# A change to a kernel

A Trainium2 kernel in raw Bass. Each change is traced through the code before it is run; then its result is given, and at the end why.

## The inputs

From the reference program:

~~~python
D_MODEL = 1024
BATCH = 1
SEQ = 256
DEPTH = 1
D_MIX = D_MODEL
HEAD_DIM = 64
G_WIDTH = D_MIX // 4
R_WIDTH = 3 * D_MIX // 8
M_WIDTH = D_MIX - G_WIDTH - R_WIDTH
G_HEADS = G_WIDTH // HEAD_DIM
R_HEADS = R_WIDTH // HEAD_DIM
M_HEADS = M_WIDTH // HEAD_DIM
CHUNK = 128
W_LORA = 64
A_LORA = 64
G_LORA = 128
CONV_K = 3
G_PROJ = 2 * G_WIDTH
R_PROJ = 3 * R_WIDTH + W_LORA + A_LORA + G_LORA
M_PROJ = 4 * M_WIDTH + 4 * M_HEADS
P_IN = G_PROJ + R_PROJ + M_PROJ
N_EXPERTS = 32
TOP_K = 4
D_FF = D_MODEL
SWIGLU_LIMIT = 7.0
SWIGLU_ALPHA = 1.702
MOE_BLOCK = 256
LN_EPS = 1e-5
RWKV_GN_EPS = 64e-5
DEEPNORM_ALPHA = (2 * DEPTH) ** 0.25
DEEPNORM_BETA = (8 * DEPTH) ** -0.25
kernel_name = 'hybrid_gmlp_rwkv7_mlstm_moe_encoder'
~~~

The reference program's inputs, by name, type and shape:

~~~text
x: float32 [1, 256, 1024]
w_in: float32 [1, 1024, 3480]
gmlp_ln_g: float32 [1, 256]
gmlp_ln_b: float32 [1, 256]
gmlp_ws: float32 [1, 4, 128, 128]
gmlp_bs: float32 [1, 4, 128]
rwkv_mu: float32 [1, 2, 1408]
rwkv_w0: float32 [1, 2, 384]
rwkv_w2: float32 [1, 2, 64, 384]
rwkv_a0: float32 [1, 2, 384]
rwkv_a2: float32 [1, 2, 64, 384]
rwkv_g2: float32 [1, 128, 384]
rwkv_k_k: float32 [1, 384]
rwkv_k_a: float32 [1, 384]
rwkv_r_k: float32 [1, 6, 64]
rwkv_ln_g: float32 [1, 384]
rwkv_ln_b: float32 [1, 384]
mlstm_conv_w: float32 [1, 3, 768]
mlstm_conv_b: float32 [1, 768]
mlstm_gate_b: float32 [1, 24]
mlstm_ln_g: float32 [1, 384]
w_out: float32 [1, 1024, 1024]
ln1_g: float32 [1, 1024]
ln1_b: float32 [1, 1024]
router_w: float32 [1, 1024, 32]
router_b: float32 [1, 32]
exp_w1: float32 [1, 32, 1024, 2048]
exp_b1: float32 [1, 32, 2048]
exp_w2: float32 [1, 32, 1024, 1024]
exp_b2: float32 [1, 32, 1024]
ln2_g: float32 [1, 1024]
ln2_b: float32 [1, 1024]
~~~

## The kernel

This version passes the check below. Parts that the changes do not touch are left out, as marked.

~~~python
import numpy as np
import concourse.bass as bass
from concourse import mybir
from contextlib import ExitStack
P = 128
D = 1024
S = 256
KD = D // P
NCH = S // P
HD = 64
RH = 6
RW = RH * HD
NP = RH // 2
GW = 256
NE = 32
# ... lines 16 to 32 left out
ALPHA = 2.0 ** 0.25
# ... lines 34 to 53 left out
        before = (row < col) if d == 0 else (row > col)
# ... lines 55 to 82 left out
OUT_ORDER = ((0, 1), (5, 6), (2, 3), (7, 4))
TOK_TILES = [(p, c) for p in "FGH" for c in range(NCH)]
def encoder_kernel(nc, t, out, dbg=None):
# ... lines 86 to 91 left out
    with ctx:
# ... lines 93 to 98 left out
        bank = [ctx.enter_context(nc.psum_tensor(f"bank{i}", [P, 512], f32)) for i in range(8)]
# ... lines 100 to 122 left out
        def pview(b, o, *shape):
            n = int(np.prod(shape))
            a = bank[b][:, o:o + n]
            names = "abcd"[:len(shape)]
            if len(shape) == 1:
                return a
            return a.rearrange(f"p ({' '.join(names)}) -> p {' '.join(names)}",
                               **{k: v for k, v in zip(names[1:], shape[1:])})
# ... lines 131 to 133 left out
        x_tok = view(carve(2048), NCH, D)
        o_xT = carve(2048)
        xT = view(o_xT, KD, S)
# ... lines 137 to 163 left out
        top[0] = o_even + SLOT + KD * NE + NE + 2 * KD - NP * S
# ... lines 165 to 226 left out
        wout = [rview(h, 0, KD, 512) for h in range(2)]
        top[0] = o_even + SLOT
        assert o_cst == o_xT + SLOT
        LN_GAP = 2 * F - (2 * KD * NE + KD * NE + NE + 2 * KD + 2 * NE + D)
        rw = view(carve(KD * NE), KD, NE)
        rb = view(carve(NE), NE)
        lncol = view(carve(2 * KD), 2, KD)
        rwg = view(carve(2 * KD * NE), 2, KD, NE)
# ... lines 235 to 239 left out
        mr = view(carve(NCH * 8), NCH, 8)
        mlg = view(carve(NCH * NE), NCH, NE)
        mcum = view(carve(NCH * NE), NCH, NE)
        msk = view(carve(NCH * NE), NCH, NE)
        gates = view(carve(NCH * NE), NCH, NE)
        al_id = view(carve(P), P)
        o_fixed = o_even + SLOT
        assert top[0] <= o_fixed + 4 * D
        top[0] = o_fixed + 5 * D
        fixed_w1 = view(o_fixed, 2, 2 * F)
        fixed_w2 = view(o_fixed + 4 * D, 1, D)
        posm = view(carve(NCH * (NE * MAXPASS + 1)), NCH, NE * MAXPASS + 1)
        gatex = view(carve(NCH * (NE * MAXPASS + 1)), NCH, NE * MAXPASS + 1)
        small = view(carve(32), 32)
        bias = view(carve(F), F)
        lnraw = kst[:, C_TRI0:C_TRI0 + P]
        hot = view(carve(NE * MAXPASS + 1), NE * MAXPASS + 1)
        sel = view(carve(NCH * SLOTS), NCH, SLOTS)
        esel = view(carve(SLOTS), SLOTS)
        all_gT = (kst[:, C_ONES:C_ONES + P], hot[:, 0:P])
        gsel = view(carve(NCH * P), NCH, P)
        o_xs = carve(512)
        xs = view(o_xs, 4, P)
        ur = view(o_xs, 512)
        gT = view(carve(S), S)
        hr = view(carve(512), 512)
        sg = xsr = view(carve(512), 512)
        o_hT = carve(512)
# ... lines 268 to 273 stand in the diff
        BUF = ((False, o_even), (True, 4), (True, 5), (True, 2), (True, 3), (False, POOLN - 2 * SLOT), (False, o_cst),
               (True, 0), (True, 1), (False, o_xT))
        def buffer(b, *shape):
            in_ring, o = BUF[b]
            return rview(o, 0, *shape) if in_ring else view(o, *shape)
        w1b = [buffer(b, 2, 2 * F) for b in range(NBUF)]
        w2b = [buffer(b, 4, D) for b in range(NBUF)]
        lne = buffer(5, 2, 2, D)[:, 0]
        read_order = [(e, q) for e in range(NE - 2) for q in range(6)]
        read_order += [(e, q) for e in (NE - 2, NE - 1) for q in range(4)]
        read_order += [(e, q) for e in (NE - 2, NE - 1) for q in (4, 5)]
        stream = [r for r in read_order if r not in ((FIXED_E, 0), KEPT)]
        nth = {r: n for n, r in enumerate(stream)}
        assert len(stream) == NBUF * LOADS
        ident = kst[:, C_ID:C_ID + P]
        tri0 = kst[:, C_TRI0:C_TRI0 + P]
        ones = kst[:, C_ONES:C_ONES + P]
        iota = kst[:, C_IOTA:C_IOTA + P]
        def scan_const(o, n):
            return cst[:, o - NKEEP:o - NKEEP + n]
        bones = scan_const(C_BONE, P)
        hsel = scan_const(C_HSEL, 2)
        def mask_nq(d):
            return scan_const(C_MASK2 + 3 * P * d, 256)
        def mask_mp(d):
            return scan_const(C_MASK2 + 3 * P * d + P, 256)
        def tri(d, inclusive):
            return scan_const(C_MASK2 + 3 * P * d + P * inclusive, P)
# ... lines 302 to 340 left out
        s_y = sem("residual_sum_ready")
# ... lines 342 to 401 left out
        s_mix = sem("out_proj_done")
        s_x1 = sem("x1_ready")
        s_x1t = sem("residual_sum_transposed")
        s_x1e = sem("residual_sumT_evacuated")
        s_lg = sem("logits_done")
# ... lines 407 to 472 left out
        def _(sp):
            def load_piece(p):
                _, n, slot = PIECES[p]
                sp.dma_start(rview(slot, 0, KD * n), t["w_in_" + p]).then_inc(s_piece[p], 16)
            x_T = t["x_T"].rearrange("p (k s) -> p k s", k=KD)
            sp.dma_start(xT[:, 0:4], x_T[:, 0:4]).then_inc(s_xT[0], 16)
            _, n, slot = PIECES["C"]
            sp.dma_start(rview(slot, 0, KD * P), t["w_in_C"][:, 0:KD * P]).then_inc(s_first, 16)
            sp.dma_start(xT[:, 4:8], x_T[:, 4:8]).then_inc(s_xT[1], 16)
            sp.dma_start(rview(slot, KD * P, KD * (n - P)), t["w_in_C"][:, KD * P:]).then_inc(s_piece["C"], 16)
# ... lines 483 to 488 left out
            sp.dma_start(x_tok, x_d).then_inc(s_late, 16)
# ... lines 490 to 499 left out
            sp.dma_start(wout[0], w_out[:, :, 0:512]).then_inc(s_wout, 16)
            sp.wait_ge(s_proj, NT + 6)
            sp.dma_start(wout[1], w_out[:, :, 512:1024]).then_inc(s_wout, 16)
# ... lines 503 to 545 left out
                        load(loop_from + j, FIRST + g * GROUP + (NBUF + j) // 6, (NBUF + j) % 6)
                for n in range(loop_from + per * rounds, len(stream)):
                    written_out(n)
            sp.wait_ge(s_ops, NP)
            load(0, 0, 0)
            sp.dma_start(rw, t["router_w"][0].rearrange("(k p) e -> p k e", p=P)).then_inc(s_rw, 16)
            sp.dma_start(rb, row_bc(t["router_b"][0])).then_inc(s_rw, 16)
            sp.dma_start(lncol, t["ln1_cols"].rearrange("p (a k) -> p a k", a=2)).then_inc(s_rw, 16)
            sp.wait_ge(s_grow, 2)
            sp.dma_start(rows_d, row1[0:RH].rearrange("p d t -> p (d t)")).then_inc(s_mrow, 16)
            sp.wait_ge(s_mrow, 16)
            row = rows_d[1:RH].rearrange("h n -> (h n)")
            sp.dma_start(rowb[:, 1:RH].rearrange("p h d t -> p (h d t)"), row_bc(row)).then_inc(s_mb[1], 16)
            sp.wait_ge(s_o, NP - 1)
            load(1, 0, 1)
            sp.wait_ge(s_arg, RH)
            load(2, 0, 2)
            sp.wait_ge(s_o, NP)
            load(3, 0, 3)
            sp.wait_ge(s_ot, NP)
            load(4, 0, 4)
            sp.wait_ge(s_grp, 7)
            sp.dma_start(lnr, ln_rows[:, 0:2]).then_inc(s_late, 16)
            for g in range(2):
                sp.dma_start(bias[NE * g:NE * g + NE], t["exp_b1"][0][:, F * g:F * g + F]).then_inc(s_bias, 16)
            for g in (2, 3):
                sp.dma_start(bias[NE * g:NE * g + NE], t["exp_b2"][0]).then_inc(s_bias, 16)
            load(5, 0, 5)
# ... lines 574 to 582 stand in the diff
            sp.dma_start(fixed_w1[:, 0:1], ew1[FIXED_E][0][:, 0:1]).then_inc(s_fixed, 16)
            sp.wait_ge(s_x1, NCH)
            sp.dma_start(w1b[9][:, 1], ew1[1][3][:, 1]).then_inc(s_buf[9], 16)
            sp.wait_ge(s_rexp, 1)
            sp.wait_ge(s_moe, 2)
            sp.wait_ge(s_gath, 1)
            sp.dma_start(fixed_w1[:, 1:2], ew1[FIXED_E][0][:, 1:2]).then_inc(s_fixed, 16)
            sp.wait_ge(s_pos, 1)
            rows4 = t["ln_rows"][0, 2 * D:4 * D].rearrange("(a q n) -> a q n", a=4, q=4)
            for i in range(4):
                sp.dma_start(lnraw[32 * i:32 * i + 4], rows4[i]).then_inc(s_late2, 16)
            weight_stream(0, 1)
            npass = sp.value_load(npass_i[0:1, 0:1], min_val=1, max_val=MAXPASS)
            with sp.If(npass > 1):
                with sp.Fori(1, npass) as p:
                    sp.wait_ge(s_w2, p * (2 * NE))
                    for n in range(NBUF):
                        load(n, *stream[n])
                    weight_stream(p * NE, p * 2 + 1)
            for n in range(4):
                if n < 3:
                    sp.wait_ge(s_fin, n + 1)
                else:
                    sp.wait_ge(s_finp, 1)
                c, cols = n // 2, slice(512 * (n % 2), 512 * (n % 2) + 512)
                sp.dma_start(out_d[:, c, cols], x_tok[:, c, cols]).then_inc(s_out, 16)
            sp.wait_ge(s_out, 16 * 4)
        @block.scalar
        def _(act):
# ... lines 612 to 619 left out
            def base_of(i):
# ... lines 621 to 624 left out
                if i < NR:
# ... lines 626 to 629 left out
                    A(base[:, i % 2], bank[i % 4][:, 0:S], ACT.Copy, scale=own[:, m:m + 1]).then_inc(s_base, 1)
# ... lines 631 to 663 left out
            A(vtok[:, 0], bank[4][:, 0:RW], ACT.Copy)
            A(vtok[:, 1], bank[5][:, 0:RW], ACT.Copy).then_inc(s_vev, 1)
# ... lines 666 to 668 left out
            A(gate_r[:, 0], bank[6][:, 0:RW], ACT.Copy)
            A(gate_r[:, 1], bank[7][:, 0:RW], ACT.Copy).then_inc(s_vev, 1)
# ... lines 671 to 678 left out
            def key_scales(pt):
# ... lines 680 to 682 left out
                A(b["rrk"], rT[:, pt], ACT.Copy, scale=par("rk", pt))
                A(b["kka"], kT[:, pt], ACT.Copy, scale=par("ka", pt)).then_inc(s_ksc, 1)
# ... lines 685 to 691 left out
            def token_values(j):
                act.wait_ge(s_proj, NT + j + 1)
                A(mv[:, j, :, 0:HD], bank[(NT + j) % 4][:, 0:RW].rearrange("p (h e) -> p h e", h=RH),
                  ACT.Copy).then_inc(s_base, 1)
            def out_gates(j):
# ... lines 697 to 699 left out
                A(gt[:, j - 2], b[:, RW:RW + 24], ACT.Copy).then_inc(s_base, 1)
# ... lines 701 to 737 left out
            def turned_in(pt, n, d):
                act.wait_ge(s_xn, 2 * NL * pt + 2 * n + d + 1)
                y = pview(1 + 4 * d, 0, 4, P)
                if n < NL - 1:
                    A(by_late(ym[:, d], d, n + 1), split(y, d, n + 1), ACT.Copy).then_inc(s_xup, 1)
                else:
                    A(ym[:, d], y, ACT.Copy).then_inc(s_xup, 1)
            def identities():
                for d in range(2):
                    A(ym[:, d], ident.unsqueeze(1).broadcast_to([P, 4, P]), ACT.Copy).then_inc(s_yid, 1)
            act.wait_ge(s_ops, NP - 1)
            identities()
            for pt in range(NP):
                for n in range(1, NL):
# ... lines 752 to 754 left out
                    for d in range(2):
                        act.wait_ge(s_tt, 12 * pt + 2 * n + d - 1)
                        A(tT[:, d], pview(4 * d + 2, 0, 2, P), ACT.Copy).then_inc(s_tev, 1)
                        if n == 2:
                            A(bktok[:, d], pview(4 * d + 2, 256, 2, P), ACT.Copy).then_inc(s_bkev, 1)
# ... lines 760 to 772 left out
                for step in range(2):
                    for d in range(2):
                        c = d if step == 0 else 1 - d
                        act.wait_ge(s_w, 4 * pt + 2 * step + d + 1)
                        A(wbuf[:, d, c::2], pview(4 * d, 0, 2, HD), ACT.Copy).then_inc(s_wev, 1)
                    if step == 0:
                        factors(2 * pt + 1)
                    for d in range(2):
                        c = d if step == 0 else 1 - d
                        act.wait_ge(s_u, 4 * pt + 2 * step + d + 1)
                        A(ubuf[:, d, c::2], pview(4 * d + 2, 256, 4, HD)[:, c::2], ACT.Copy).then_inc(s_uev, 1)
                    if step == 0:
                        for d in range(2):
                            act.wait_ge(s_h, 2 * pt + d + 1)
                            for h in range(2):
                                hp = slice(HD * h, HD * h + HD)
                                last = A(hst[hp, d, hp], bank[4 * d][hp, 0:HD], ACT.Copy, scale=gam[hp, pt, d:d + 1])
                            last.then_inc(s_hev, 1)
                act.wait_ge(s_o, pt + 1)
                A(oT, pview(3, 0, NCH, P), ACT.Copy).then_inc(s_oTe, 1)
                if pt < NP - 1:
                    identities()
            for g in range(3):
                act.wait_ge(s_gT, g + 1)
                A(xT[:, 2 * g:2 * g + 2, :], pview(g, 0, 2, S), ACT.Copy).then_inc(s_gTe, 1)
            inv_root("m")
            inv_root("r")
            act.wait_ge(s_gT, 4)
            A(xT[:, 6:8, :], pview(3, 0, 2, S), ACT.Copy).then_inc(s_gTe, 1)
            def wide_root(n):
                act.wait_ge(s_var2, n)
                v = mvar[:, (n - 1) % 2, 1:2]
                achain[0] += 1
                A(v, v, ACT.Ln).then_inc(s_ach, 1)
                act.wait_ge(s_ach, achain[0])
                A(v, v, ACT.Exp, scale=-0.5).then_inc(s_std2, 1)
            def turned_back(n):
                act.wait_ge(s_x1t, n + 1)
# ... lines 811 to 818 stand in the diff
                last = A(gates[:, c], lg[:, c], ACT.Exp, bias=small[:, c:c + 1])
            last.then_inc(s_rexp, 1)
            nc.scalar.preload_act_table_set("sigmoid_and_others")
            act.wait_ge(s_moe, 1)
            def gate_sigmoid(it):
                act.wait_ge(s_hg, it + 1)
                A(sg, hr, ACT.Sigmoid, scale=1.702).then_inc(s_hs, 1)
            def token_rows(it, older=None):
                act.wait_ge(s_gath, it + 1)
                if older is not None:
                    act.wait_ge(s_hm, older * 2 + 2)
                for h in range(2):
                    A(xsr[:, 256 * h:256 * h + 256], bank[7][:, 256 * h:256 * h + 256], ACT.Copy).then_inc(s_xsr, 1)
            def gate_turned(it, b):
                act.wait_ge(s_gts, it + 1)
                A(gT, bank[b][:, 0:S], ACT.Copy).then_inc(s_gtev, 1)
            def all_gates_turned(p):
                act.wait_ge(s_gpt, p + 1)
                for c in range(NCH):
                    last = A(all_gT[c][2 * NE:], bank[7][2 * NE:, P * c:P * c + P], ACT.Copy, scale=small[2 * NE:, 13:14])
                last.then_inc(s_gpe, 1)
            def hidden_turned(it, dst, b):
                act.wait_ge(s_htr, it + 1)
                A(dst, pview(b, 0, 4, P), ACT.Copy).then_inc(s_htev, 1)
            def tokens(it, after=None):
                act.wait_ge(s_gtr2, it + 1)
                if after is not None:
                    act.wait_ge(s_ht, after + 1)
                for h in range(2):
                    A(xs[:, 2 * h:2 * h + 2], pview(6, 256 * h, 2, P), ACT.Copy).then_inc(s_xs, 1)
            def expert_out(it, b):
                act.wait_ge(s_w2, it * 2 + 2)
                A(ysb, bank[b][:, :], ACT.Copy).then_inc(s_yev, 1)
# ... lines 852 to 878 left out
            for c in range(NCH):
                act.wait_ge(s_var2, NCH + c + 1)
                v = mvar[:, c, 1:2]
                if c:
                    A(small[:, 23:24], mvar[:, c, 0:1], ACT.Copy, scale=-1.0).then_inc(s_ach, 1)
# ... lines 884 to 887 left out
                if c == 0:
                    act.wait_ge(s_spr, 1)
                    for i in range(2):
                        A(lne[:, 0, 512 * i:512 * i + 512], bank[4 + i][:, :], ACT.Copy).then_inc(s_spe, 1)
            act.wait_ge(s_std2, 2 * NCH)
            achain[0] += 1
            A(small[:, 23:24], small[:, 23:24], ACT.Copy, scale=mvar[:, 1, 1:2]).then_inc(s_ach, 1)
            act.wait_ge(s_ach, achain[0])
            A(x_tok[:, 1, 512:1024], bank[3][:, :], ACT.Identity, bias=small[:, 23:24],
              scale=mvar[:, 1, 1:2]).then_inc(s_cen, 1)
            act.wait_ge(s_spr, 2)
            A(lne[:, 1, 512:1024], bank[7][:, :], ACT.Copy).then_inc(s_spe, 1)
        @block.tensor
        def _(pe):
            mm = nc.tensor.matmul
            tr = nc.tensor.transpose
# ... lines 904 to 914 left out
            def t_tile(i):
# ... lines 916 to 922 left out
                w = rview(PIECES[p][2], KD * col, KD, P)
                for k in range(KD):
                    if i == 0 and k == 4:
                        pe.wait_ge(s_xT[1], 16)
                    last = mm(bank[i % 4][:, 0:S], w[:, k], xT[:, k], start=(k == 0), stop=(k == KD - 1))
                last.then_inc(s_proj, 1)
            def tok_tile(j):
# ... lines 930 to 933 left out
                w = rview(PIECES[p][2], 0, KD, n)
                for k in range(KD):
                    last = mm(bank[(NT + j) % 4][:, 0:n], xT[:, k, P * c:P * c + P], w[:, k, :],
                              start=(k == 0), stop=(k == KD - 1))
# ... lines 938 to 967 left out
            for c in range(NCH):
                for pt in range(NP):
                    last = tr(bank[4 + c][:, P * pt:P * pt + P], vT[:, pt, P * c:P * c + P], ident)
# ... lines 971 to 982 left out
            for k in range(4):
                for c in range(NCH):
                    last = tr(bank[4 + k // 2][0:RH, S * (k % 2) + P * c:S * (k % 2) + P * c + P],
                              gt[:, c, RH * k:RH * k + RH], ident)
# ... lines 987 to 1007 left out
            def weigh(h):
# ... lines 1009 to 1012 left out
                nd = pview(7, 0, 2, NCH, 65)
# ... lines 1014 to 1019 left out
            def gate_cols():
                pe.wait_ge(s_grow, 2)
                for kind, r in ((0, row3), (1, row0)):
                    for d in range(2):
                        for c in range(NCH):
                            i = 12 * (2 * kind + d) + RH * c
                            tr(bank[7][:, i:i + RH], r[0:RH, d, P * c:P * c + P], ident[0:RH, 0:RH])
            def scans_turned(pt, b):
# ... lines 1028 to 1030 left out
                for c in range(NCH):
                    last = tr(bank[b][:, P * c:P * c + P], oT[:, c], ident)
# ... lines 1033 to 1046 left out
            for pt in range(NP):
# ... lines 1048 to 1060 left out
                def key_products(d):
# ... lines 1062 to 1065 left out
                    for c in range(NCH):
                        for h in range(2):
                            hp = slice(HD * h, HD * h + HD)
                            last = mm(pview(key_bank(pt, d, h), 0, 2, 256)[:, c], kt[hp, d, c],
# ... lines 1070 to 1072 left out
                def neighbours(d):
                    pe.wait_ge(s_prev, 4 * pt + 2 * d + 2)
                    for j in range(4):
                        last = mm(pview(4 * d + 1, 0, 4, P)[:, j], ym[:, d, j], ident, is_transpose=True, start=(j == 0),
                                  stop=False, skip_group_check=True)
                    last.then_inc(s_xn, 1)
                def cross(n, d):
                    pe.wait_ge(s_me, 12 * pt + 2 * n + d - 1)
                    for jj in range(2):
                        last = mm(pview(4 * d, 0, 2, P)[:, jj], m_early[(n - 1) % 4][:, d, jj],
                                  y_late(d)[:, 2 * jj:2 * jj + 2], start=True, stop=True)
                    last.then_inc(s_a, 1)
                def turn_early(n, d):
                    for jj in range(2):
                        last = tr(pview(4 * d + 2, 0, 2, P)[:, jj], y_early(d)[:, jj], ident)
                    last.then_inc(s_tt, 1)
                def update(n, d):
                    pe.wait_ge(s_g, 12 * pt + 2 * n + d - 1)
                    pe.wait_ge(s_tev, 12 * pt + 2 * n + d - 1)
                    for jj in range(2):
                        last = mm(part(pview(4 * d + 1, 2 * P * jj, 2, P), n, 1 - d), tT[:, d, jj], gm[:, d, jj],
# ... lines 1094 to 1103 left out
                for n in range(1, NL):
                    for d in range(2):
# ... lines 1106 to 1109 left out
                        if n == 2:
                            tr(pview(4 * d + 2, 0, 4, P)[:, 2], bt[:, d, d], ident)
                            tr(pview(4 * d + 2, 0, 4, P)[:, 3], kt[:, d, d], ident)
# ... lines 1113 to 1117 left out
                    if n == 1 and pt == NP - 1:
                        pe.wait_ge(s_gv, 1)
                        pe.wait_ge(s_nqe, 4 * pt + 4)
                        for g in range(4):
                            last = mm(pview(3, P * g, NCH, HD), wsT[:, g], gel[:, :, GW + HD * g:GW + HD * g + HD],
# ... lines 1123 to 1140 left out
                for step in range(2):
# ... lines 1142 to 1154 left out
                    for d in range(2):
# ... lines 1156 to 1159 left out
                        for h in range(2):
                            j = 2 * h + c
                            last = mm(pview(4 * d + 2, 256, 4, HD)[:, j], ym[:, d, j], wbuf[:, d, j], start=True, stop=True)
# ... lines 1163 to 1168 left out
                                mm(bank[4 * d][hp, 0:HD], bktok[:, d, 0, hp], ubuf[:, d, 2 * h + d], start=True, stop=False)
                                last = mm(bank[4 * d][hp, 0:HD], bktok[:, d, 1, hp], v_of(d, h), start=False, stop=True)
                            last.then_inc(s_h, 1)
                        scores(2 * pt + 1)
                pe.wait_ge(s_uev, 4 * pt + 4)
                pe.wait_ge(s_pt, 2 * pt + 2)
                for c in range(NCH):
                    for d in range(2):
                        for h in range(2):
                            j = 2 * h + c
                            mm(bank[3][HD * h:HD * h + HD, P * c:P * c + P], ubuf[:, d, j], mp[:, d, 0, j],
                               start=(d == 0), stop=False)
                        for h in range(2):
                            j = 2 * h + c
                            mm(bank[3][HD * h:HD * h + HD, P * c:P * c + P], v_of(c, h), nqT[:, d, j, P:2 * P],
                               start=False, stop=False)
                    last = mm(bank[3][:, P * c:P * c + P], hst[:, 1 - c], ar[:, 1 - c, c, 1], start=False, stop=True)
                last.then_inc(s_o, 1)
            def turn_group(g):
                pe.wait_ge(s_grp, 7 if g == 3 else 5)
                for n, k in enumerate(OUT_ORDER[g]):
                    for c in range(NCH):
                        last = tr(pview(g, 0, 2, S)[:, n, P * c:P * c + P], grp[:, c, P * k:P * k + P], ident)
                last.then_inc(s_gT, 1)
            def out_proj(c, hf, ks):
                for k in ks:
                    last = mm(bank[4 + 2 * c + hf][:, :], xT[:, k, P * c:P * c + P],
# ... lines 1196 to 1201 stand in the diff
                    last = tr(pview(n, 0, 4, P)[:, k], x_tok[:, c, P * (4 * q + k):P * (4 * q + k + 1)], ident)
                last.then_inc(s_x1t, 1)
            def logits(c, q):
                pe.wait_ge(s_x1e, 2 * c + q + 1)
                for k in range(4 * q, 4 * q + 4):
                    last = mm(bank[4 + c][:, 0:NE], xT[:, k, P * c:P * c + P], rwg[:, 0, k], start=(k == 0),
                              stop=(k == KD - 1))
                if q:
                    last.then_inc(s_lg, 1)
            def residual(c, halves=range(2)):
                pe.wait_ge(s_x1, c + 1)
                for hf in halves:
                    mm(bank[2 * c + hf][:, :], al_id, x_tok[:, c, 512 * hf:512 * hf + 512], start=True, stop=False,
                       skip_group_check=True)
            pe.wait_ge(s_wout, 32)
            weigh(2 * NP - 1)
            scans_turned(NP - 1, 6)
            for g in range(3):
                turn_group(g)
            pe.wait_ge(s_gTe, 3)
            for hf in range(2):
                out_proj(0, hf, range(6))
            turn_group(3)
            pe.wait_ge(s_rws, 1)
            mm(bank[2][:, 0:2 * NE], ones, rsum.rearrange("p a e -> p (a e)"), start=True, stop=True).then_inc(s_rwb, 1)
            out_proj(1, 0, range(2))
            pe.wait_ge(s_gTe, 4)
            for hf in range(2):
                out_proj(0, hf, (6, 7))
            out_proj(1, 0, range(2, KD))
            pe.wait_ge(s_y, 2)
# ... lines 1233 to 1252 stand in the diff
            mm(place, tri0, msk[:, 0], start=True, stop=True)
            mm(base_of_c1, ones, msk[:, 0], start=True, stop=False)
            mm(total, ones, msk[:, 0], start=True, stop=False)
            residual(0, (1,))
            mm(bank[3][:, :], al_id, x_tok[:, 0, 512:1024], start=True, stop=True)
            pe.wait_ge(s_msk, 2)
            mm(base_of_c1, tri0, msk[:, 1], start=False, stop=True)
            mm(total, ones, msk[:, 1], start=False, stop=True).then_inc(s_pos, 1)
            def gather_rows():
                for c in range(NCH):
                    for hf in range(2):
                        last = mm(bank[7][SLOTS * hf:SLOTS * hf + SLOTS, :], sel[:, c], x_tok[:, c, 512 * hf:512 * hf + 512],
                                  start=(c == 0), stop=(c == NCH - 1))
                last.then_inc(s_gath, 1)
            def gather_turn(n):
                pe.wait_ge(s_xsr, n * 2 - 1)
                for j in range(4):
                    if j == 2:
                        pe.wait_ge(s_xsr, n * 2)
                    o = 256 * (j // 2) + j % 2
                    last = tr(pview(6, 0, 4, P)[:, j], xsr[:, o:o + 255:2], ident)
                last.then_inc(s_gtr2, 1)
            def combine(c, stop, done=None, last_to=None):
                for hf in range(2):
                    hp = slice(SLOTS * hf, SLOTS * hf + SLOTS)
                    last = mm(bank[2 * c + hf][:, :], gT[hp, P * c:P * c + P], ysb[hp, :], start=False, stop=stop,
                              skip_group_check=True)
# ... lines 1280 to 1290 left out
            def first_layer(it, loaded, half_used=False, gates_of=None):
                for q in range(4):
# ... lines 1293 to 1296 left out
                    for n, (g, k) in enumerate(order):
                        lhs = xs[:, k % 4, SLOTS * (k // 4):SLOTS * (k // 4) + SLOTS]
                        for hf in range(2):
                            hp = slice(SLOTS * hf, SLOTS * hf + SLOTS)
                            o = F * g + 512 * hf
                            last = mm(bank[4 + g][hp, :], lhs, row(k % 2)[:, o:o + 512], start=False,
                                      stop=(k == KD - 1), skip_group_check=(k < 2))
# ... lines 1304 to 1314 left out
            def w2_row(k, hidden, b, w):
                for hf in range(2):
                    last = mm(bank[b][SLOTS * hf:SLOTS * hf + SLOTS, :],
                              hidden[:, k % 4, SLOTS * (k // 4):SLOTS * (k // 4) + SLOTS],
                              w[:, 512 * hf:512 * hf + 512], start=(k == 0), stop=(k == KD - 1))
# ... lines 1320 to 1332 left out
            def turn_gates(it, b):
                pe.wait_ge(s_gsel, it + 1)
                for c in range(NCH):
                    last = tr(bank[b][:, P * c:P * c + P], gsel[:, c], ident)
                last.then_inc(s_gts, 1)
            def turn_hidden(it, b):
                pe.wait_ge(s_ht, it + 1)
                for j in range(4):
                    last = tr(pview(b, 0, 4, P)[:, j], hr[:, j:j + 509:4], ident)
# ... lines 1342 to 1346 left out
            def turn_all_gates():
                pe.wait_ge(s_moe, 2)
                for c in range(NCH):
                    for g in (2, 3):
                        last = mm(bank[7][NE * g:NE * g + NE, P * c:P * c + P], gatex[:, c, 0:NE], ident, start=True, stop=True)
# ... lines 1352 to 1456 left out
            for half in range(2):
                for j in range(4):
                    for i in (2 * half, 2 * half + 1):
                        r = slice(32 * i, 32 * i + 4)
                        one_row = ident[r, 32 * i + j:32 * i + j + 1].broadcast_to([4, P])
# ... lines 1462 to 1464 left out
        def _(pool):
# ... lines 1466 to 1495 left out
            xe = x_tok[:, 1, 512:1024]
# ... lines 1497 to 1500 left out
            nc.gpsimd.tensor_tensor(xe, xe, lne[:, 1, 512:1024], ALU.add).then_inc(s_finp, 1)
        @block.vector
        def _(dve):
# ... lines 1504 to 1506 left out
            def link(ins):
                steps[0] += 1
                ins.then_inc(s_dch, 1)
                dve.wait_ge(s_dch, steps[0])
            def norm_mean(which, a, w):
                mean = stat[which][0][:, 0:a.shape[1]]
                link(V.tensor_reduce(mean, a, X, ALU.add))
                link(V.tensor_scalar(mean, mean, 1.0 / w, None, ALU.mult))
                link(V.tensor_tensor(a, a, spread(mean, w), ALU.subtract))
            def norm_var(which, a, tmp, w, eps):
                var = stat[which][1][:, 0:a.shape[1]]
                link(V.tensor_tensor(tmp, a, a, ALU.mult))
                link(V.tensor_reduce(var, tmp, X, ALU.add))
                V.tensor_scalar(var, var, 1.0 / w, eps, ALU.mult, ALU.add).then_inc(s_var, 1)
# ... lines 1521 to 1531 left out
            V.tensor_scalar(own, own, 1.0, None, ALU.add).then_inc(s_own, 1)
            def shifted(i):
# ... lines 1534 to 1543 left out
                link(V.scalar_tensor_tensor(b[:, 1:S], src[:, 0:S - 1], prev, b[:, 1:S], ALU.mult, ALU.add))
                V.scalar_tensor_tensor(dst[:, 0:S - 1], src[:, 1:S], nxt, b[:, 0:S - 1], ALU.mult, ALU.add)
# ... lines 1546 to 1563 left out
            def prep_scan(pt):
                srel = prep_[pt]["srel"]
                dve.wait_ge(s_sig, pt + 1)
                for d in range(2):
                    for c in range(NCH):
# ... lines 1569 to 1572 left out
                        last = V.tensor_tensor_scan(o, ones, i, 0.0, ALU.mult, ALU.add)
                link(last)
            def prep_relative(pt):
# ... lines 1576 to 1579 left out
                V.tensor_tensor(gam[:, pt], sref[:, :, 0], sref[:, :, 1], ALU.add)
# ... lines 1581 to 1583 left out
            def prep_keys(pt):
                b = prep_[pt]
                dve.wait_ge(s_ksc, pt + 1)
                link(V.scalar_tensor_tensor(b["tmpk"], icl[pt], -1.0, wide(b["kka"], 2), ALU.add, ALU.mult))
                link(V.tensor_tensor(b["kdir"], b["tmpk"], wide(kT[:, pt], 2), ALU.add))
                link(V.tensor_tensor(b["kds"], b["kdir"][:, 0], b["kdir"][:, 1], ALU.add))
# ... lines 1590 to 1624 left out
            for d in range(2):
                V.tensor_scalar(r3[:, d], bank[4][0:RH, S * d:S * d + S], gbias[0:RH, d:d + 1], None, ALU.add)
                last = V.tensor_scalar(r0[:, d], bank[5][0:RH, S * d:S * d + S], gbias[0:RH, 2 + d:3 + d], None, ALU.add)
            link(last)
            V.scalar_tensor_tensor(r1, r0, -1.0, r0, ALU.mult, ALU.max).then_inc(s_grow, 1)
            def gate_sums():
                dve.wait_ge(s_gact, 1)
                link(V.scalar_tensor_tensor(r0, r0, 0.0, r1, ALU.min, ALU.subtract))
                for d in range(2):
# ... lines 1634 to 1637 left out
                    last = V.tensor_tensor_scan(b, on, a, 0.0, ALU.mult, ALU.add)
                link(last)
            def gate_maxima():
# ... lines 1641 to 1647 left out
                V.tensor_tensor(r0, r1, r2, ALU.add).then_inc(s_grow, 1)
            gv = gel[:, :, GW:2 * GW]
            def gmlp_out():
                dve.wait_ge(s_gmix, 1)
                for g in range(4):
                    last = V.scalar_tensor_tensor(grp[:, :, HD * g:HD * g + HD], pview(3, P * g, NCH, HD), par("bs", g),
                                                  gel[:, :, HD * g:HD * g + HD], ALU.add, ALU.mult)
                group_done(last)
            def args(h):
# ... lines 1657 to 1659 left out
                for d, col, sc, t0, n in ((0, 0, 0, 0, S), (0, S, 1, P, P), (1, 0, 0, 0, P), (1, P, 1, 0, S)):
                    last = V.tensor_scalar(ebuf[:, d, col:col + n], rowb[:, h, d, t0:t0 + n],
                                           gcolm[:, d, sc, h:h + 1], 0.0, ALU.add, ALU.max)
# ... lines 1663 to 1671 left out
            def divide(h):
# ... lines 1673 to 1675 left out
                nd = pview(7, 0, 2, NCH, 65)
# ... lines 1677 to 1682 left out
                V.tensor_tensor(hm[:, :, h % 2], ntmp[:, 0], ntmp[:, 1], ALU.add).then_inc(s_hn, 1)
                dve.wait_ge(s_hn, h + 1)
            groups = [0]
            def group_done(ins):
                groups[0] += 1
                ins.then_inc(s_grp, 1)
            def scans_out(pt, b):
                dve.wait_ge(s_ot, pt + 1)
                V.tensor_copy(orw, pview(b, 0, NCH, 2, HD)).then_inc(s_oev, 1)
# ... lines 1692 to 1697 left out
            def rwkv_out(pt):
                o2 = orw.rearrange("p c h e -> p c (h e)")
                link(V.tensor_tensor(o2, o2, rows("rg", pt), ALU.mult))
                link(V.tensor_tensor(o2, o2, rows("rb", pt), ALU.add))
                link(V.tensor_tensor(sq, vtok[:, :, P * pt:P * pt + P].rearrange("p c (h e) -> p c h e", h=2),
                                     spread(bsum[:, :, 2 * pt:2 * pt + 2], HD), ALU.mult))
                link(V.tensor_tensor(o2, o2, sq.rearrange("p (c h) e -> p c (h e)", c=NCH), ALU.add))
# ... lines 1705 to 1708 left out
            for pt in range(NP):
                def masked(d, n):
                    dve.wait_ge(s_a, 12 * pt + 2 * n + d - 1)
                    V.tensor_tensor(gm[:, d], pview(4 * d, 0, 2, P), wide(gmask(n), 2), ALU.mult).then_inc(s_g, 1)
                def key_products(d, h):
                    dve.wait_ge(s_nqf, 4 * pt + 2 * d + h + 1)
                    V.tensor_tensor(nqT[:, d, 2 * h:2 * h + 2], pview(key_bank(pt, d, h), 0, 2, 256),
                                    wide(mask_nq(d), 2), ALU.mult).then_inc(s_nqe, 1)
                for d in range(2):
                    near = scan_const(C_X1 + P * d, P).bitcast(i32)
                    dve.wait_ge(s_yid, 2 * pt + d + 1)
                    for h in range(2):
                        dve.wait_ge(s_prod, 4 * pt + 2 * d + h + 1)
                        V.copy_predicated(ym[:, d, 2 * h:2 * h + 2], wide(near, 2), pview(4 * d + h, 0, 2, 2, P)[:, :, 1])
                    for h in range(2):
                        V.tensor_tensor(mp[:, d, :, 2 * h:2 * h + 2].rearrange("p a c s -> p c a s"), pview(4 * d + h, 0, 2, 2, P),
# ... lines 1725 to 1734 left out
                for n in range(1, NL):
# ... lines 1736 to 1748 left out
                    if n == (3 if pt else 2):
                        dve.wait_ge(s_bs, pt + 1)
                        if pt == 0:
                            V.tensor_copy(emt, pview(7, 24, 2, NCH, RH)).then_inc(s_gcol, 1)
                            V.tensor_scalar(gcolm, pview(7, 0, 2, NCH, RH), -1.0, None, ALU.mult).then_inc(s_gcol, 1)
                            dve.wait_ge(s_gcol, 2)
                        V.tensor_copy(bsum[:, :, 2 * pt:2 * pt + 2], pview(7, 64, NCH, 2)).then_inc(s_bev, 1)
# ... lines 1756 to 1774 left out
                if pt:
                    mlstm_out(pt - 1)
                    dve.wait_ge(s_grp, groups[0])
                else:
                    link(V.tensor_tensor(gv, gv, wide(lnb[:, 0:GW], 2), ALU.mult))
                    V.tensor_tensor(gv, gv, wide(lnb[:, GW:2 * GW], 2), ALU.add).then_inc(s_gv, 1)
                divide(2 * pt)
                weights(2 * pt + 1)
                if pt:
                    rwkv_out(pt - 1)
                    dve.wait_ge(s_grp, groups[0])
            divide(2 * NP - 1)
            norm_mean("m", flat(hm), HD)
            norm_var("m", flat(hm), sq, HD, LN_EPS)
            scans_out(NP - 1, 6)
            norm_mean("r", flat(orw), HD)
            norm_b("m", flat(hm), HD)
            norm_var("r", flat(orw), sq, HD, GN_EPS)
            mlstm_out(NP - 1)
            norm_b("r", flat(orw), HD)
            rwkv_out(NP - 1)
            def half(a, c, hf):
                return a[:, c, 512 * hf:512 * hf + 512]
            V.memset(mr, BIG)
            dve.wait_ge(s_rw, 48)
            for i in range(2):
                last = V.tensor_tensor(rwg[:, i], rw, spread(lncol[:, i], NE), ALU.mult)
            link(last)
            for i in range(2):
                last = V.tensor_reduce(rsum[:, i], rwg[:, i].rearrange("p k e -> p e k"), X, ALU.add)
            last.then_inc(s_rws, 1)
            V.tensor_scalar(al_id, ident, ALPHA, None, ALU.mult).then_inc(s_al, 1)
            V.memset(small[:, 20:21], LN_EPS).then_inc(s_al, 1)
            link(V.memset(hot[0:2 * NE], 0.0))
            for i in range(MAXPASS):
                for g in range(2):
                    gp = slice(NE * g, NE * g + NE)
                    last = V.tensor_copy(hot[gp, NE * i:NE * i + NE], ident[gp, gp])
            link(last)
            V.tensor_scalar(esel[0:2 * NE], ones[0:2 * NE, 0:SLOTS], hot[0:2 * NE, 0:1], None, ALU.mult).then_inc(s_esel, 1)
            def residual_sum(c, hf):
# ... lines 1816 to 1826 stand in the diff
                                                  lnr[:, 0, 512 * hf:512 * hf + 512], ALU.subtract, ALU.mult)
# ... lines 1828 to 1834 stand in the diff
                dve.wait_ge(s_lg, c + 1)
                link(V.scalar_tensor_tensor(lg[:, c], rrow[:, 0], mvar[:, c, 0:1], bank[4 + c][:, 0:NE], ALU.mult, ALU.add))
                link(V.scalar_tensor_tensor(lg[:, c], lg[:, c], mvar[:, c, 1:2], rrow[:, 1], ALU.mult, ALU.add))
                link(V.max(mx[:, c], lg[:, c]))
                link(V.tensor_copy(mr[:, c, 0:TOPK], mx[:, c, 0:TOPK]))
                link(V.match_replace(mlg[:, c], mr[:, c], lg[:, c], -BIG))
                V.tensor_tensor(msk[:, c], mlg[:, c], lg[:, c], ALU.not_equal).then_inc(s_msk, 1)
                V.tensor_scalar(small[:, c:c + 1], mx[:, c, 0:1], -1.0, None, ALU.mult).then_inc(s_rexp_in, 1)
            dve.wait_ge(s_late, 32)
            for hf in range(2):
                residual_sum(0, hf)
            for hf in range(2):
                sum_stats(0, hf)
            centred(0)
            dve.wait_ge(s_rwb, 1)
            V.tensor_scalar(rrow[:, 0], bank[2][:, 0:NE], -1.0, None, ALU.mult)
# ... lines 1851 to 1861 stand in the diff
            dve.wait_ge(s_pos, 1)
            dve.wait_ge(s_msk, NCH)
            link(V.tensor_reduce(small[:, 12:13], bank[4][:, 0:NE], X, ALU.max))
            link(V.tensor_scalar(small[:, 16:16 + MAXPASS], iota[:, 0:SLOTS:SLOTS // MAXPASS], float(MAXPASS),
                                 small[:, 12:13], ALU.mult, ALU.is_lt))
            link(V.tensor_reduce(small[:, 12:13], small[:, 16:16 + MAXPASS], X, ALU.add))
            V.tensor_scalar(npass_i[:, :], small[:, 12:13], 0.0, None, ALU.add).then_inc(s_moe, 1)
            link(V.scalar_tensor_tensor(mcum, pview(6, 0, NCH, NE), 1.0, msk, ALU.add, ALU.mult))
            for i in range(MAXPASS):
                last = V.tensor_scalar(posm[:, :, NE * i:NE * i + NE], mcum, -1.0 - SLOTS * i, None, ALU.add)
                if i == 0:
                    link(last)
                    for c in range(NCH):
                        last = V.tensor_scalar(sel[:, c], iota[:, 0:SLOTS], posm[:, c, 0:1], None, ALU.is_equal)
                    last.then_inc(s_sel, 1)
            V.reciprocal(small[:, 13:14], small[:, 12:13])
            dve.wait_ge(s_rexp, 1)
            link(V.tensor_tensor(gates, gates, msk, ALU.mult))
            link(V.tensor_reduce(small[:, 8:10], gates, X, ALU.add))
            link(V.reciprocal(small[:, 8:10], small[:, 8:10]))
            link(V.tensor_tensor(gates, gates, spread(small[:, 8:10], NE), ALU.mult))
            for i in range(MAXPASS):
                V.tensor_copy(gatex[:, :, NE * i:NE * i + NE], gates)
            V.memset(posm[:, :, NE * MAXPASS:], -1.0)
            link(V.memset(gatex[:, :, NE * MAXPASS:], 0.0))
            nc.vector.sem_inc(s_moe, 1)
            dve.wait_ge(s_moe, 2)
            npass = dve.value_load(npass_i[0:1, 0:1], min_val=1, max_val=MAXPASS)
            with dve.Fori(0, npass) as p:
                with dve.Fori(0, NE) as e:
# ... lines 1892 to 1905 left out
                    V.tensor_scalar(hr, bank[4][:, :], 7.0, None, ALU.min).then_inc(s_hg, 1)
# ... lines 1907 to 1909 left out
                    V.tensor_tensor(hr, hr, sg, ALU.mult).then_inc(s_hm, 1)
                    dve.wait_ge(s_hm, it * 2 + 2)
                    V.scalar_tensor_tensor(hr, ur, 1.0, hr, ALU.add, ALU.mult).then_inc(s_ht, 1)
            halves = [(c, hf) for c in range(NCH) for hf in range(2)]
            for n, (c, hf) in enumerate(halves):
                dve.wait_ge(s_all, npass * 4 + n)
                last = V.bn_stats(bns[:, c, hf], bank[n][:, :])
                if hf:
                    link(last)
                    V.bn_aggr(mvar[:, c], bns[:, c].rearrange("p a b -> p (a b)")).then_inc(s_var2, 1)
            def centred_half(n):
# ... lines 1921 to 1924 left out
                V.scalar_tensor_tensor(x_tok[:, c, cols], bank[n][:, :], mvar[:, c, 0:1], lne[:, 0, cols], ALU.subtract,
                                       ALU.mult).then_inc(s_dch, 1)
                return steps[0]
            def scaled_half(n, centred_at):
# ... lines 1929 to 1934 left out
                V.scalar_tensor_tensor(x_tok[:, c, cols], x_tok[:, c, cols], mvar[:, c, 1:2], bank[6 + n % 2][:, :], ALU.mult,
                                       ALU.add).then_inc(s_fin, 1)
# ... lines 1937 to 1944 left out
def kernel(**inputs):
# ... lines 1946 to 1959 left out
    laid("x_T", given("x")[0].T.reshape(KD, P, S).transpose(1, 0, 2).reshape(P, KD * S))
    w_in = given("w_in")[0].reshape(KD, P, PIN)
    for p, (c0, n, _) in PIECES.items():
        w = w_in[:, :, c0:c0 + n]
        if p in "CABDE":
            w = w.reshape(KD, P, n // P, P).transpose(1, 2, 0, 3)
        else:
            w = w.transpose(1, 0, 2)
        laid("w_in_" + p, w.reshape(P, KD * n))
# ... lines 1969 to 1976 left out
    g, b = (np.asarray(inputs[n]).reshape(KD, P).T for n in ("ln1_g", "ln1_b"))
    arrays["in_ln1_cols"] = np.ascontiguousarray(np.concatenate([g, b], axis=1))
    t["ln1_cols"] = nc.dram_tensor("in_ln1_cols", (P, 2 * KD), f32, kind="ExternalInput").ap()
# ... lines 1980 to 1989 left out
~~~

## The check

Each version is built for the chip and then run in the instruction-level simulator with its race detector on. The run must end, and the outputs must be finite and agree with the reference within bounds. A version can fail by a data race, a semaphore race, a deadlock, NaN or inf, wrong values, a read of memory that it has not written, or a refusal by the build. The simulator fills memory that was never written with NaN and refuses most reads of bytes that still belong to an earlier tile.

## Change 1, to the kernel above

~~~diff
--- before.py
+++ after.py
@@ -268,6 +268,7 @@
         hT, ysb = view(o_hT, 4, P), view(o_hT, 512)
         bns = view(carve(2 * NCH * 6), NCH, 2, 6)
         mvar = view(carve(4), NCH, 2)
+        bns_c1 = hr[:, 0:24].rearrange("p (a b) -> p a b", a=4)
         assert top[0] + 2 * SLOT <= POOLN and mix_top <= POOLN - SLOT
         o_kept = POOLN - SLOT
         kept_w1 = view(o_kept, 2, 2 * F)
@@ -574,9 +575,9 @@
             load(6, 1, 0)
             sp.dma_start(fixed_w2, ew2[FIXED_E][1][:, 3:4]).then_inc(s_fixed, 16)
             for h in range(2):
-                sp.wait_ge(s_mix, 3 + h)
+                sp.wait_ge(s_mix, 3 + 2 * h)
                 load(7 + h, 1, 1 + h)
-            sp.wait_ge(s_x1e, 2 * NCH)
+            sp.wait_ge(s_x1e, 5)
             sp.wait_ge(s_lg, NCH)
             sp.dma_start(w1b[9][:, 0], ew1[1][3][:, 0]).then_inc(s_fixed, 16)
             sp.wait_ge(s_msk, NCH)
@@ -811,8 +812,11 @@
                 c, q = n // 2, n % 2
                 A(xT[:, 4 * q:4 * q + 4, P * c:P * c + P], pview(n, 0, 4, P), ACT.Copy).then_inc(s_x1e, 1)
             wide_root(1)
-            for n in range(4):
+            for n in range(3):
                 turned_back(n)
+            for qt in range(2):
+                act.wait_ge(s_x1t, 4 + qt)
+                A(xT[:, 4 + 2 * qt:6 + 2 * qt, P:2 * P], pview((3, 1)[qt], 0, 2, P), ACT.Copy).then_inc(s_x1e, 1)
             wide_root(2)
             for c in range(NCH):
                 act.wait_ge(s_rexp_in, c + 1)
@@ -1196,6 +1200,23 @@
                               wout[hf][:, OUT_ORDER[k // 2][k % 2]], start=(k == 0), stop=(k == KD - 1))
                 if k == KD - 1:
                     last.then_inc(s_mix, 1)
+            def out_proj_quarter(qt, ks):
+                for k in ks:
+                    last = mm(bank[7 - qt][:, 0:S], xT[:, k, P:2 * P],
+                              wout[1][:, OUT_ORDER[k // 2][k % 2], S * qt:S * qt + S], start=(k == 0), stop=(k == KD - 1))
+                if k == KD - 1:
+                    last.then_inc(s_mix, 1)
+            def turn_quarter(qt):
+                for k in range(2):
+                    o = 512 + S * qt + P * k
+                    last = tr(pview((3, 1)[qt], 0, 2, P)[:, k], x_tok[:, 1, o:o + P], ident)
+                last.then_inc(s_x1t, 1)
+            def logits_of_c1(ks, copies):
+                pe.wait_ge(s_x1e, copies)
+                for k in ks:
+                    last = mm(bank[5][:, 0:NE], xT[:, k, P:2 * P], rwg[:, 0, k], start=(k == 0), stop=(k == KD - 1))
+                if k == KD - 1:
+                    last.then_inc(s_lg, 1)
             def turn_sum(n):
                 c, q = n // 2, n % 2
                 for k in range(4):
@@ -1233,20 +1254,24 @@
             turn_sum(0)
             turn_sum(1)
             pe.wait_ge(s_oev, NP)
-            out_proj(1, 1, range(4))
+            out_proj_quarter(0, range(6))
             logits(0, 0)
             logits(0, 1)
-            out_proj(1, 1, (4, 5))
+            out_proj_quarter(0, (6, 7))
             pe.wait_ge(s_y, 3)
             pe.wait_ge(s_rwr, 1)
             turn_sum(2)
-            out_proj(1, 1, (6, 7))
-            logits(1, 0)
+            out_proj_quarter(1, range(3))
             pe.wait_ge(s_y, 4)
-            turn_sum(3)
+            turn_quarter(0)
+            out_proj_quarter(1, range(3, KD))
+            logits_of_c1(range(3), 3)
+            pe.wait_ge(s_y, 5)
+            turn_quarter(1)
+            logits_of_c1(range(3, 6), 4)
+            logits_of_c1((6, 7), 5)
             pe.wait_ge(s_al, 1)
             residual(0, (0,))
-            logits(1, 1)
             place, base_of_c1 = (bank[6][:, NE * i:NE * i + NE] for i in range(2))
             total = bank[4][:, 0:NE]
             pe.wait_ge(s_msk, 1)
@@ -1816,11 +1841,21 @@
                 dve.wait_ge(s_mix, 2 * c + hf + 1)
                 V.scalar_tensor_tensor(half(x_tok, c, hf), half(x_tok, c, hf), ALPHA, bank[4 + 2 * c + hf][:, :],
                                        ALU.mult, ALU.add).then_inc(s_y, 1)
+            def quarter(qt):
+                return x_tok[:, 1, 512 + S * qt:512 + S * qt + S]
+            def residual_quarter(qt):
+                dve.wait_ge(s_mix, 4 + qt)
+                V.scalar_tensor_tensor(quarter(qt), quarter(qt), ALPHA, bank[7 - qt][:, 0:S],
+                                       ALU.mult, ALU.add).then_inc(s_y, 1)
+            def quarter_stats(n):
+                dve.wait_ge(s_y, 3 + max(0, n - 1))
+                link(V.bn_stats(bns_c1[:, n], x_tok[:, 1, S * n:S * n + S]))
             def sum_stats(c, hf):
                 dve.wait_ge(s_y, 2 * c + hf + 1)
                 link(V.bn_stats(bns[:, c, hf], half(x_tok, c, hf)))
             def centred(c):
-                link(V.bn_aggr(mvar[:, c], bns[:, c].rearrange("p a b -> p (a b)")))
+                groups = bns_c1 if c else bns[:, 0]
+                link(V.bn_aggr(mvar[:, c], groups.rearrange("p a b -> p (a b)")))
                 V.tensor_scalar(mvar[:, c, 1:2], mvar[:, c, 1:2], LN_EPS, None, ALU.add).then_inc(s_var2, 1)
                 for hf in range(2):
                     last = V.scalar_tensor_tensor(half(grp, c, hf), half(x_tok, c, hf), mvar[:, c, 0:1],
@@ -1828,7 +1863,7 @@
                 link(last)
                 dve.wait_ge(s_std2, c + 1)
             def scaled(c):
-                dve.wait_ge(s_x1t, 2 * c + 2)
+                dve.wait_ge(s_x1t, 3 * c + 2)
                 V.scalar_tensor_tensor(x_tok[:, c], grp[:, c], mvar[:, c, 1:2], lnr[:, 1], ALU.mult,
                                        ALU.add).then_inc(s_x1, 1)
             def choose(c):
@@ -1851,11 +1886,13 @@
             link(V.tensor_tensor(rrow[:, 1], bank[2][:, NE:2 * NE], rb, ALU.add))
             nc.vector.sem_inc(s_rwr, 1)
             residual_sum(1, 0)
-            sum_stats(1, 0)
+            for n in range(2):
+                quarter_stats(n)
             scaled(0)
             choose(0)
-            residual_sum(1, 1)
-            sum_stats(1, 1)
+            for qt in range(2):
+                residual_quarter(qt)
+                quarter_stats(2 + qt)
             centred(1)
             choose(1)
             scaled(1)
~~~

### Trace

1. The diff, in order.
 - `bns_c1`: a [P, 4, 6] view over `hr[:, 0:24]`.
 - SP: the wait before `load(8,…)` goes from `s_mix` 4 to 5; the `s_x1e` wait before the `w1b[9]` load goes from 4 to 5.
 - ACT: `turned_back` runs for n = 0..2, then two quarter copies from banks 3 and 1 into `xT` rows 4:6 and 6:8, columns P:2P.
 - PE: new `out_proj_quarter` (banks 7, 6), `turn_quarter` (banks 3, 1), `logits_of_c1` (bank 5).
 - PE order: quarters replace `out_proj(1, 1, …)`, `turn_sum(3)` and `logits(1, …)`.
 - DVE: `residual_quarter`, `quarter_stats`; `centred(1)` aggregates `bns_c1`; `scaled` waits `s_x1t` at 3c + 2; the main sequence follows.

2. `bns_c1`. `hr` is 512 floats and 24 are taken. `quarter_stats(n)` writes 6 floats for n = 0, 1, 2, 3, each of four equal 256-column groups, all linked before `bn_aggr` reads 24 values. The printed writes of `hr` for experts come later on DVE itself. Every byte is written before it is read.

3. Counts of `s_mix`. Do the waits match the increments? `out_proj(0, 0)`, `(0, 1)` and `(1, 0)` give 1, 2, 3; quarter 0 gives 4, quarter 1 gives 5. SP waits 3 for ring slot 0 (`wout[0]`, last read by `out_proj(1, 0)`) and 5 for ring slot 1 (`wout[1]`, last read by quarter 1). DVE waits `4 + qt`, that is 4 and 5. All are reached, and neither weight buffer is overwritten early.

4. Counts of `s_y`. `residual_sum` gives 1, 2, 3 and the quarters give 4, 5. `quarter_stats` waits 3, 3, 4, 5 for n = 0..3. PE waits 4 before `turn_quarter(0)` and 5 before `turn_quarter(1)`, which read `x_tok` columns 512:768 and 768:1024 of chunk 1. The columns match the writes.

5. Counts of `s_x1t` and `s_x1e`. Three full turns and two quarter turns give 5. ACT waits 1, 2, 3, then 4, 5. `scaled(0)` waits 2 and `scaled(1)` waits 5, after all transposes that read `x_tok[:, 1]`. `s_x1e` reaches 5; PE waits 3, 4, 5 for logits k 0..2, 3..5, 6..7, whose rows were written by copy 3, copies 3 and 4, and copy 5. The SP wait of 5 plus `s_lg` 2 covers the last use of `xT`. No deadlock appears in these counts.

6. PSUM banks. Bank 6 for quarter 1: `residual_sum(1, 0)` reads bank 6 and raises `s_y` to 3, and PE waits 3 before `turn_sum(2)`, hence before quarter 1. Bank 7 for quarter 0: it follows the `s_oev` wait, and the earlier `turn_group(3)` wait on seven groups comes after the last `divide`. Bank 3 for `turn_quarter(0)`: the group-3 evacuation is covered by `s_gTe` 4. Bank 1 for `turn_quarter(1)`: `logits(0, 1)` has waited `s_x1e` 2, so `turned_back(1)` is done. Bank 5: `s_y` 2 covers its residual read. The interleaved groups (7 with 4, 6 with 3, 5 with 1) are in different banks, so no `first_mm` clears another's bits; the Trainium skill's PSUM page limits that clear to one bank. Later, `residual(0, (1,))` into bank 1 and the matmul into bank 3 follow the wait on 5 copies, and `place` in bank 6 follows `s_y` 5.

7. `xT` as source and destination at once. ACT fills `xT` with the mixed output (`A(xT[:, 2 * g:2 * g + 2, :], …)`, `s_gTe`), and `out_proj_quarter` reads `xT[:, k, P:2 * P]`. ACT then reuses the same tensor for the transposed residual sum: `turned_back(2)` has c = 1, q = 0 and writes `xT[:, 0:4, P:2P]`, having waited only for `s_x1t` 3. Are all out-projection reads of rows 0..3, columns P:2P issued before `s_x1t` reaches 3?

8. In the old order, `out_proj(1, 1, range(4))` and `(4, 5)` stood before `turn_sum(2)`, and only `(6, 7)` after it. Copy 3 overwrote rows 0..3, which were finished; rows 6 and 7 were overwritten only after `turn_sum(3)`.

9. In the new order PE runs quarter 0 k 0..7, then `turn_sum(2)` (which raises `s_x1t` to 3), then `out_proj_quarter(1, range(3))`. That reads `xT[:, 0]`, `[:, 1]`, `[:, 2]` at columns P:2P, exactly bytes that `turned_back(2)` writes. After the `s_y` 4 wait and `turn_quarter(0)` (`s_x1t` 4), `out_proj_quarter(1, range(3, KD))` reads k = 3 (also written by copy 3) and k = 4, 5 (written by ACT's `qt` = 0 copy into rows 4:6 after `s_x1t` 4).

10. Could another wait hold ACT back? Before copy 3 ACT passes `wide_root(1)`, which waits `s_var2` 1 from `centred(0)`, and `turned_back(0)` and `(1)`, which wait `s_x1t` 1 and 2. None depends on quarter 1. Before copy 4 ACT waits `s_x1t` 4, raised by the last transpose of `turn_quarter(0)`, issued before k 3..7. The engines have independent streams ordered only by semaphores, as the Trainium skill's architecture page states, so PE program order after the increment constrains nothing on ACT. Nothing on the PE side waits for `s_x1e` 3 before quarter 1 either. The read and the write are unordered in both directions.

11. Only quarter 1 is affected: quarter 0 ended before `turn_sum(2)`, and matmuls complete in program order on that engine. `wout[1]` and the banks remain protected.

12. Weighing. The counts, the banks and `bns_c1` hold, so a hang or a refused read is unlikely. The unordered pair in steps 9 and 10 exists on every schedule: ACT's write of `xT[:, 0:4, P:2P]` against PE's quarter-1 reads of rows 0..3, and a second pair on rows 4 and 5. Depending on timing the values would also be wrong, but the race detector should object first. The forecast is a data race on `xT`.

Verdict before the run: it fails with a data race (chance of passing: 4 in 100).

### Result

The version failed with a data race.

~~~text
RaceCondition: Single-core race (core 0)
WRITE(pool) without proper synchronization with prior op READ(pool) which is PE instruction #814, but this WRITE is only synchronized with PE instructions through #813.
Prior Instruction I-3112 :  PE Matmult out=[dt.float32@bank6_set:[[512, 128], [1, 256]]] in=[dt.float32@ring_set+4352:[[24576, 128], [1, 256]], dt.float32@pool_set+2688:[[32652, 128], [1, 128]]] start_tensor_calc=True stop_tensor_calc=False tile_size=(128, 128) tile_position=(0, 0) 
Current Instruction I-1853 : ACT Activation wait:S[residual_sum_transposed]>=3 out=[dt.float32@pool_set+2688:[[32652, 128], [256, 4], [1, 128]]] in=[dt.float32@bank2_set:[[512, 128], [1, 512]], 0, 1, 0] func=ActivationFunctionType.Copy  update:S[residual_sumT_evacuated]++1
~~~

## Trying a fix

Steps 9 and 10 found it: #814 is quarter 1's k = 0 matmul into bank 6, I-1853 is `turned_back(2)`, and `s_x1t` 3 covers PE only through #813. Quarter 1 must read rows 0..3 before `turn_sum(2)` and rows 4, 5 before `turn_quarter(0)`.

~~~diff
--- before.py
+++ after.py
@@ -1261,9 +1261,10 @@
             pe.wait_ge(s_y, 3)
             pe.wait_ge(s_rwr, 1)
+            out_proj_quarter(1, range(4))
             turn_sum(2)
-            out_proj_quarter(1, range(3))
+            out_proj_quarter(1, (4, 5))
             pe.wait_ge(s_y, 4)
             turn_quarter(0)
-            out_proj_quarter(1, range(3, KD))
+            out_proj_quarter(1, (6, 7))
             logits_of_c1(range(3), 3)
             pe.wait_ge(s_y, 5)
~~~

Each `s_x1t` increment now follows every quarter-1 read of the rows its copy overwrites; rows 6 and 7 are read before `turn_quarter(1)`. Bank 6 still follows `s_y` 3, the k order stays whole, and no count changes, so a deadlock is unlikely. The remaining risk is a race hidden by the first one, likeliest in `bns_c1`: lines left out may hold an earlier use of the bytes under `hr`. A pass is expected. Chance of passing: 85 in 100.

The patched version passed the check.

The pass confirms that the reads now end before each overwrite, and that the `hr` overlap feared in the forecast did not show; the patched version was not run on a chip. The patch cures the fault with no more order than the rows need. Four quarter-1 matmuls now precede `turn_sum(2)`, and six instead of three precede `turn_quarter(0)`. The quarters stay. The part for rows 4 and 5 was not run alone.

## Why change 1 failed

The rule is in the Trainium skill's architecture page: engines run in parallel and synchronize only through semaphores. An increment on a matmul or transpose covers the PE reads issued up to it, since matmuls complete in program order, and none issued later.

In the passing kernel `out_proj(1, 1, …)` had finished rows 0 to 5 before `turn_sum(2)` and rows 6 and 7 before `turn_sum(3)`, so each `s_x1t` count covered the reads.

A chip could give wrong sums too: k = 3 waits behind `s_y` 4, while ACT may already have overwritten row 3 (not run).

The trace in hindsight. Steps 9 and 10 decided it, and they hold: the run stopped on the pair they name.

Step 6 rests partly on left-out lines: the bodies that raise `s_grp` to seven and the earlier `scans_out` calls that raise `s_oev`. The patched version passes with the same banks, `bns_c1` and counts, which settles those doubts and the counts of steps 3 to 5 for the simulator. The second pair of step 9, rows 4 and 5 at `s_x1t` 4, was not reached by the failing run; the patched version orders it by issuing `out_proj_quarter(1, (4, 5))` before `turn_quarter(0)`.

To carry over. When a change moves reads past the instruction whose increment releases another engine's overwrite of the bytes they read, recheck which reads that count still covers, row by row and column by column. Program order on the reading engine alone does not protect a read issued after that instruction; the overwrite then needs another wait that covers the read.
